# A change to a kernel

A Trainium2 kernel in Tile. Each change is traced through the code before it is run; then its result is given, and at the end why.

## The inputs

From the reference program:

~~~python
D_MODEL = 1024
BATCH = 1
SEQ = 1024
DEPTH = 1
DEC_BATCH = 8
DEC_SEQ = 8
PAST_LEN = 8192
PAGE_SIZE = 128
PLE_DIM = 256
NORM_EPS = 1e-6
GLA_HEADS = 4
GLA_DK = 64
GLA_DV = 128
GLA_KEY = GLA_HEADS * GLA_DK
GLA_VAL = GLA_HEADS * GLA_DV
GLA_GATE_RANK = 16
GLA_GATE_TEMP = 16.0
GLA_CHUNK = 16
GDN_HEADS = 4
GDN_DK = 128
GDN_DV = 128
GDN_KEY = GDN_HEADS * GDN_DK
GDN_VAL = GDN_HEADS * GDN_DV
GDN_CHUNK = 64
CONV_WIDTH = 4
CONV_CH = 2 * GDN_KEY + GDN_VAL
IN_SPLITS = (GLA_KEY, GLA_KEY, GLA_VAL, GLA_GATE_RANK, GLA_VAL,
             CONV_CH, GDN_HEADS, GDN_HEADS, GDN_VAL,
             D_MODEL, D_MODEL)
IN_COLS = sum(IN_SPLITS)
kernel_name = "hybrid_gla_gated_deltanet_decode_step"
_drawn_inputs = setup_inputs
def setup_inputs(seed: int = 0) -> dict:
    key = jax.random.key(seed)
    ks = jax.random.split(key, 24)
    f32 = jnp.float32
    nrm = lambda k, shape, scale: jax.random.normal(k, shape, f32) * scale
    dt = jnp.exp(jax.random.uniform(ks[12], (DEPTH, GDN_HEADS), f32,
                                    minval=float(np.log(1e-3)), maxval=float(np.log(1e-1))))
    return {
        "x_prompt": nrm(ks[0], (BATCH, SEQ, D_MODEL), 1.0),
        "x_sample": nrm(ks[1], (DEC_BATCH, DEC_SEQ, D_MODEL), 1.0),
        "state_gla": nrm(ks[2], (DEPTH, DEC_BATCH, GLA_HEADS, GLA_DK, GLA_DV), 0.5),
        "state_gdn": nrm(ks[3], (DEPTH, DEC_BATCH, GDN_HEADS, GDN_DK, GDN_DV), 0.5),
        "state_conv": nrm(ks[4], (DEPTH, DEC_BATCH, CONV_WIDTH - 1, CONV_CH), 1.0),
        "p_prompt": nrm(ks[5], (DEPTH, BATCH, SEQ, PLE_DIM), 1.0),
        "p_sample": nrm(ks[6], (DEPTH, DEC_BATCH, DEC_SEQ, PLE_DIM), 1.0),
        "norm_w": 1.0 + nrm(ks[7], (DEPTH, D_MODEL), 0.02),
        "w_in": nrm(ks[8], (DEPTH, D_MODEL, IN_COLS), D_MODEL ** -0.5),
        "w_gla_gate": nrm(ks[9], (DEPTH, GLA_GATE_RANK, GLA_KEY), GLA_GATE_RANK ** -0.5),
        "b_gla_gate": nrm(ks[10], (DEPTH, GLA_KEY), 0.1),
        "gla_norm_w": 1.0 + nrm(ks[11], (DEPTH, GLA_DV), 0.02),
        "conv_w": nrm(ks[13], (DEPTH, CONV_WIDTH, CONV_CH), CONV_WIDTH ** -0.5),
        "gdn_a_log": jnp.log(jax.random.uniform(ks[14], (DEPTH, GDN_HEADS), f32, minval=1.0, maxval=16.0)),
        "gdn_dt_bias": dt + jnp.log(-jnp.expm1(-dt)),
        "gdn_norm_w": 1.0 + nrm(ks[15], (DEPTH, GDN_DV), 0.02),
        "w_up_gla": nrm(ks[16], (DEPTH, GLA_VAL, D_MODEL), GLA_VAL ** -0.5),
        "w_up_gdn": nrm(ks[17], (DEPTH, GDN_VAL, D_MODEL), GDN_VAL ** -0.5),
        "w_out": nrm(ks[18], (DEPTH, D_MODEL, D_MODEL), D_MODEL ** -0.5),
        "w_ple_gate": nrm(ks[19], (DEPTH, D_MODEL, D_MODEL), D_MODEL ** -0.5),
        "w_ple": nrm(ks[20], (DEPTH, PLE_DIM, D_MODEL), PLE_DIM ** -0.5),
        "final_norm_w": 1.0 + nrm(ks[21], (D_MODEL,), 0.02),
    }
def setup_inputs(seed=0):
    import zlib
    import numpy as np
    out = dict(_drawn_inputs(seed))
    spreads = {}
    factors = {}
    for name, (base, spread) in spreads.items():
        noise = np.random.default_rng([zlib.crc32(name.encode()), seed]).standard_normal(out[name].shape)
        drawn = base * np.exp(spread * noise) if base else spread * noise
        out[name] = __import__('jax').numpy.asarray(drawn.astype(out[name].dtype))
    for name, factor in factors.items():
        out[name] = (out[name] * factor).astype(out[name].dtype)
    return out
~~~

## The kernel

This version passes the check below. Parts that the changes do not touch are left out, as marked.

~~~python
from contextlib import ExitStack
import numpy as np
import concourse.bass as bass
import concourse.tile as tile
from concourse import mybir
from concourse._compat import with_exitstack
F32 = mybir.dt.float32
F32R = mybir.dt.float32r
U8 = mybir.dt.uint8
AF = mybir.ActivationFunctionType
ALU = mybir.AluOpType
PSUM = bass.MemoryType.PSUM
DRAM = bass.MemoryType.DRAM
P = 128
NP = 1024
NS = 64
T = NP + NS
CH = [(0, 384), (384, 384), (768, 320)]
ORDER2 = (5, 6, 7, 0, 1, 2, 3, 4)
LCH = [(0, 416), (416, 416), (832, 256)]
EPS = 1e-6
NBLK = 34
NWARM = 4
UW, HW = 1116, 512
ORDER = ("h7 h3 g0 g2 h1 g1 k0 q0 a2 g3 h4 q1 k1 v0 a1 h5 q2 a0 "
         "k2 v1 g7 h0 h2 q3 k3 v2 h6 g4 g5 g6 v3 a3 b1 b0 b2 b3")
C_ID, C_NEG, C_NGS, C_SCN, C_SEL, C_SL4, C_TRI, C_TRB, C_SEG = 0, 128, 256, 320, 384, 392, 396, 524, 652
C_K, C_N = 396, 780
V_NW, V_BG, V_GLA, V_GDN, V_FW, V_CW = 0, 8, 10, 11, 12, 20
V_N = 68
B_Q, B_K, B_GDN, B_ZA, B_ZB, B_GA, B_GB = 0, 2, 4, 16, 20, 24, 32
# ... lines 32 to 34 left out
    same = (j[:, None] // 8) == (j[None, :] // 8)
# ... lines 36 to 49 left out
    def __init__(self, units, banks):
        self.free_units, self.free_banks = units, banks
        self.tasks, self.blocked = [], False
    def spawn(self, gen):
        self.tasks.append([gen, 0])
# ... lines 55 to 71 left out
    def until(self, cond):
        while not cond():
            assert self.tick(), "the side tasks wait for each other"
    def units(self, n):
        while self.free_units < n or self.blocked:
            self.blocked = True
            yield -1
        self.free_units -= n
    def banks(self, n):
        while self.free_banks < n:
            yield -1
        self.free_banks -= n
@with_exitstack
def tile_hybrid_step(ctx: ExitStack, tc: tile.TileContext, xT, pT, wmain, wv0, wv1, wup, wout, wpg, wpl, wgate,
                     pcols, rows, cst, sconv, sgla, sgdn,
                     yT, gla_p, gdn_p, conv_p, gla_s, gdn_s, conv_s):
    nc = tc.nc
    NU, NB = 20, 5
    cp = ctx.enter_context(tc.tile_pool(name="cp", bufs=1))
    wp = ctx.enter_context(tc.tile_pool(name="wp", bufs=2))
    up = ctx.enter_context(tc.tile_pool(name="up", bufs=NU))
    mp = ctx.enter_context(tc.tile_pool(name="mp", bufs=8 - NB, space=PSUM))
    rp = ctx.enter_context(tc.tile_pool(name="rp", bufs=NB, space=PSUM))
    dp = ctx.enter_context(tc.tile_pool(name="dp", bufs=1, space=DRAM))
    rec = ExitStack()
    kp = rec.enter_context(tc.tile_pool(name="kp", bufs=1))
    xp = rec.enter_context(tc.tile_pool(name="xp", bufs=1))
    sd = _Side(NU, NB)
    def unit(name, dt=F32):
        return up.tile([P, UW], dt, tag="u", name=name)
    def half(name):
        return kp.tile([P, HW], F32, tag="half", name=name, bufs=4)
    def small(name):
        return kp.tile([P, P], F32, tag="sm", name=name, bufs=13)
    def col(name, w=NS):
        return kp.tile([P, NS], F32, tag="col", name=name, bufs=8)[:, 0:w]
    def tiny(name, w=9):
        return kp.tile([P, 18], F32, tag="tiny", name=name, bufs=32)[:, 0:w]
    def wide(name):
        return up.tile([P, 416], F32, tag="wide", name=name, bufs=4)
    def xtile(name, c, dt=F32R):
        return xp.tile([P, 8, CH[c][1]], dt, tag=("xa", "xa", "xb")[c], name=name, bufs=(4, 4, 2)[c])
    def rps(name):
        return rp.tile([P, 512], F32, tag="rp", name=name)
    def mps(name):
        return mp.tile([P, 512], F32, tag="mp", name=name)
    def ufree(n=1):
        sd.free_units += n
    def bfree(n=1):
        sd.free_banks += n
    mm = nc.tensor.matmul
    V, A, G, PE = nc.vector, nc.scalar, nc.gpsimd, nc.tensor
    load = nc.sync.dma_start
    wlist, wready, wraw = [], [], []
    def w_load(raw=False):
        if wlist:
            src, n, w, hw = wlist.pop(0)
            wr = unit("wrv") if raw else wp.tile([P, 1088], F32, tag="wr", name="wr")
            wr = wr[:, :n * w].rearrange("p (k n) -> p k n", n=w)
            load(wr, src)
            wraw.append((wr, n, w, hw))
    def w_split(eng=None, more=True, ends=None):
        if wraw:
            wr, n, w, hw = wraw.pop(0)
            wh, wl = hw(n, w)
            a = A.copy(wh, wr).ins
            b = (eng or V).tensor_tensor(wl, wr, wh.bitcast(F32), op=ALU.subtract).ins
            if ends:
                after(a, ends[0])
                after(b, ends[1])
            wready.append((wh, wl))
            if more:
                w_load()
    def w_next():
        if not wready:
            w_split()
        r = wready.pop(0)
        return r
    def hw_main(n, w):
        return tuple(wp.tile([P, 1024], F32R, tag=t, name=t, bufs=3)[:, :n * w].rearrange("p (k n) -> p k n", n=w)
                     for t in ("wh", "wl"))
    def hw_unit(n, w):
        return tuple(unit(t, F32R)[:, :n * w].rearrange("p (k n) -> p k n", n=w) for t in ("wvh", "wvl"))
    def after(ins, before):
        tc.add_manual_dep(ins, before.name, mybir.DependencyInfo(mybir.DependencyClass.NoSync, mybir.DependencyReason.DATA),
                          reason="order on the engine")
    ones = cp.tile([P, P], F32, tag="ones", name="ones")
    V.memset(ones, 1.0)
    eps_t = cp.tile([P, 4], F32, tag="eps", name="eps_t")
# ... lines 161 to 163 left out
    pc = cp.tile([P, V_N], F32, tag="pc", name="pc")
# ... lines 165 to 183 left out
    def x_sq(c):
        w = CH[c][1]
        acc = None
        for i, t in enumerate(xgr[c]):
            n = t.shape[1]
            sq = unit(f"sqx{c}{i}")[:, :n]
# ... lines 190 to 197 left out
    def x_ss(c):
        w = CH[c][1]
        ps = rps(f"ssx{c}")
        mm(ps[:, :w], ones, xac[c], start=True, stop=True)
        for i in range(w // P):
            mm(ps[:, 384 + i:385 + i], xac[c][:, i * P:(i + 1) * P], ones[:, 0:1], start=True, stop=True)
        return ps
    def x_rs(c, ps):
        w, n = CH[c][1], CH[c][1] // P
        for d, s_ in ((xs[c], ps[:, :w]), (rsr[:, 3 * c:3 * c + n], ps[:, 384:384 + n])):
            A.activation(d, s_, AF.Ln, bias=eps_c, scale=1.0 / 1024)
            A.activation(d, d, AF.Exp, scale=-0.5)
    def x_raw(c, ks=range(8)):
        if c == len(xh):
            xh.append(xtile(f"xh{c}", c))
            xl.append(xtile(f"xl{c}", c))
        for k in ks:
            nw = pc[:, V_NW + k:V_NW + k + 1]
            A.mul(xh[c][:, k], xr[c][k], nw)
            V.scalar_tensor_tensor(xl[c][:, k], xr[c][k], nw, xh[c][:, k].bitcast(F32), op0=ALU.mult, op1=ALU.subtract)
    def x_scale(c):
        for k in range(8):
            V.scalar_tensor_tensor(xr[c][k], xr[c][k], pc[:, V_NW + k:V_NW + k + 1], xs[c], op0=ALU.mult, op1=ALU.mult)
    def x_split(c):
        for k in range(8):
            A.copy(xh[c][:, k], xr[c][k])
            V.tensor_tensor(xl[c][:, k], xr[c][k], xh[c][:, k].bitcast(F32), op=ALU.subtract)
    def prod(ps, w, ws, base, hi, lo, n, size=6):
        wh, wl = ws
        seq = []
        for k in range(n):
            seq += [(wh[:, base + k], hi(k)), (wh[:, base + k], lo(k)), (wl[:, base + k], hi(k))]
        for i, (l_, r_) in enumerate(seq):
            mm(ps[:, :w], l_, r_, start=i == 0, stop=i == len(seq) - 1)
            if i % size == size - 1 and i < len(seq) - 1:
                sd.tick()
    def xprod(ps, c, ws, hh, ll):
        prod(ps, hh[c].shape[2], ws, 0, lambda k: hh[c][:, k], lambda k: ll[c][:, k], 8)
    def in_block(evac, name, chunks=(0, 1, 2), ws=None):
        if ws is None:
            ws = w_next()
            w_split()
        for c in chunks:
            o, w = CH[c]
            ps = mps(f"in{name}_{c}")
            xprod(ps, c, ws, xh, xl)
            evac(c, ps, o, w)
            sd.tick()
        return ws
    wm = lambda b: (wmain[b], 8, P, hw_main)
    wlist += [wm(B_Q), wm(B_K)] + [(wv0[i], 4, 272, hw_unit) for i in range(2)]
    wlist += [(wv1[i], 4, 264, hw_unit) for i in range(2)] + [wm(B_Q + 1), wm(B_K + 1)]
# ... lines 250 to 252 left out
    ET = mybir.EngineType
# ... lines 254 to 262 left out
    for i in range(2):
        src, n, w, _ = wlist.pop(0)
        qk_r.append((src, wp.tile([P, 1088], F32, tag="wr", name="wr")[:, :n * w].rearrange("p (k n) -> p k n", n=w)))
# ... lines 266 to 270 left out
    for _ in x0:
# ... lines 272 to 274 left out
    ps = mps("wz")
# ... lines 276 to 280 left out
        for _ in x_load(c):
            pass
    rw = kp.tile([P, 8], F32, tag="rw", name="rw")
    load(rw, rows.broadcast_to([P, 8]))
    wg = [small(f"wg{hp}") for hp in range(2)]
    for hp in range(2):
        G.memset(wg[hp], 0.0)
        load(wg[hp][0:16, :], wgate[:, hp * P:(hp + 1) * P])
    K = kp.tile([P, C_K], F32, tag="K", name="K")
# ... lines 290 to 294 left out
    mk = kp.tile([P, P], U8, tag="mk", name="mk")
    mks = kp.tile([P, NS], U8, tag="mks", name="mks")
# ... lines 297 to 300 left out
    cw = kp.tile([P, 48], F32, tag="cw", name="cw")
    nwh = kp.tile([P, 2], F32, tag="nwh", name="nwh")
    nea = kp.tile([P, 4], F32, tag="nea", name="nea")
    cvp = kp.tile([P, 12, 3], F32, tag="cvp", name="cvp")
    cvs = kp.tile([P, 12, 24], F32, tag="cvs", name="cvs")
    mh = cp.tile([P, 9], F32, tag="mh", name="mh")
    qa, ka = [None] * 2, [None] * 2
    vr = [[None] * 2 for _ in range(2)]
    vrs = kp.tile([P, 2, P], F32, tag="vrs", name="vrs")
    ab = kp.tile([P, 9, 8], F32, tag="ab", name="ab")
# ... lines 311 to 313 left out
    def q_ev(hp, rs=None):
        if rs is not None:
            return lambda c, ps, o, w: V.scalar_tensor_tensor(qa[hp][:, o:o + w], ps[:, :w], 0.125, rs,
                                                              op0=ALU.mult, op1=ALU.mult)
        return lambda c, ps, o, w: A.mul(qa[hp][:, o:o + w], ps[:, :w], 0.125)
    def k_ev(hp, rs=None):
        if rs is not None:
            return lambda c, ps, o, w: V.tensor_tensor(ka[hp][:, o:o + w], ps[:, :w], rs, op=ALU.mult)
        return lambda c, ps, o, w: A.copy(ka[hp][:, o:o + w], ps[:, :w])
    def v_tiles(hf, whs, tts, dup, raw=False, lo_last=False):
        n = (272, 264)[hf]
        out = []
        for tt in tts:
            c = tt // 3
            s = slice(P * (tt % 3), P * (tt % 3) + P)
            ps = (rps if raw else mps)(f"v{tt}_{hf}")
            for k in range(8):
                a_, b_ = whs[k // 4]
# ... lines 332 to 344 left out
            if tt < 8:
                A.copy(vr[hf][tt // 4][:, (tt % 4) * 256:(tt % 4) * 256 + 256], ps[:, :256])
            else:
                A.copy(vrs[0:NS, hf], ps[0:NS, 0:P])
                A.copy(vrs[NS:P, hf], ps[NS:P, P:256])
            if hf == 0:
                A.copy(gas[tt // 4][:, (tt % 4) * P:(tt % 4) * P + 16], ps[:, 256:272])
            else:
# ... lines 353 to 355 left out
    def v_rows(tiles):
        for tt, ps in tiles:
            r = rsr[:, tt:tt + 1]
            A.mul(vr[0][tt // 4][:, (tt % 4) * 256:(tt % 4) * 256 + 256], ps[:, :256], r)
            A.mul(gas[tt // 4][:, (tt % 4) * P:(tt % 4) * P + 16], ps[:, 256:272], r)
    def dup_x():
        dup = []
        for n_, t_ in (("h", xh[2]), ("l", xl[2])):
            d_ = unit(f"dup{n_}", F32R)[:, :NP].rearrange("p (k a n) -> p k a n", k=8, a=2)
            for a in range(2):
                A.copy(d_[:, :, a], t_[:, :, 256:320].bitcast(F32))
            dup.append(d_.rearrange("p k a n -> p k (a n)"))
        return dup
    def vrow(c, h):
        return vr[h // 2][c // 4][:, (c % 4) * 256 + (h % 2) * P:(c % 4) * 256 + (h % 2) * P + P]
    def gates():
# ... lines 372 to 384 left out
        for hp in range(2):
            bg = pc[:, V_BG + hp:V_BG + hp + 1]
            for c, (o, w) in enumerate(CH):
                yield from sd.banks(1)
                ps = rps(f"gg{hp}{c}")
# ... lines 390 to 399 left out
            for c in range(9):
                s = slice(c * P, (c + 1) * P) if c < 8 else slice(NP, T)
                d0 = one_c.broadcast_to([P, P]) if c < 8 else K[:, C_SCN:C_SCN + NS]
                V.tensor_tensor_scan(bs[hp][:, s], d0, bs[hp][:, s], 0.0, op0=ALU.mult, op1=ALU.add)
                if c % 3 == 2:
                    yield 0
            done.add(f"b{hp}")
        ufree()
    def sc(name):
        return kp.tile([P, 9, 4], F32, tag=name, name=name)
    gd, dcum, ed, ned, kdl, beta, cdec = (sc(n) for n in ("gd", "dcum", "ed", "ned", "kdl", "beta", "cdec"))
    sdec = kp.tile([P, 4, 8], F32, tag="sdec", name="sdec")
    def gdn_scalars():
        A.activation(nea, rw[:, 0:4], AF.Exp)
        V.tensor_scalar(nea, nea, -1.0, None, op0=ALU.mult)
        a3 = ab[:, :, 0:4]
        t0, t1, t2, t3 = (col(f"gs{i}", 36) for i in range(4))
        v0, v3 = (t.rearrange("p (t h) -> p t h", h=4) for t in (t0, t3))
        V.tensor_tensor(v0, a3, rw[:, 4:8].unsqueeze(1).broadcast_to([P, 9, 4]), op=ALU.add)
        A.activation(t1, t0, AF.Abs)
        A.activation(t1, t1, AF.Exp, scale=-1.0)
        A.activation(beta, ab[:, :, 4:8], AF.Exp, scale=-1.0)
# ... lines 422 to 430 left out
        V.scalar_tensor_tensor(t3, t3, 1.0, t1, op0=ALU.add, op1=ALU.mult)
        V.tensor_scalar(t0, t0, 0.0, None, op0=ALU.max)
        V.scalar_tensor_tensor(t3, t3, 2.0, t0, op0=ALU.mult, op1=ALU.add)
        V.tensor_tensor(gd, v3, nea.unsqueeze(1).broadcast_to([P, 9, 4]), op=ALU.mult)
        V.tensor_scalar(beta, beta, 1.0, None, op0=ALU.add)
# ... lines 436 to 438 left out
                        sel.unsqueeze(1).broadcast_to([P, 4, 8]), op=ALU.mult)
        yield 13
        yield from sd.banks(1)
        ps = rps("gds")
        mm(ps[:, 0:32], tri, gd[:, 0:8], start=True, stop=True)
        mm(ps[:, 32:36], trb, gd[:, 8], start=True, stop=True)
        mm(ps[:, 64:96], ones, gd[:, 0:8], start=True, stop=True)
        mm(ps[:, 96:100], seg, gd[:, 8], start=True, stop=True)
        mm(ps[:, 128:160], ones[0:NS], gsel[0:NS], start=True, stop=True)
        V.tensor_copy(dcum, ps[:, 0:36].rearrange("p (t h) -> p t h", h=4))
        A.activation(ed, dcum, AF.Exp)
        V.tensor_tensor(kdl, ps[:, 64:100].rearrange("p (t h) -> p t h", h=4), dcum, op=ALU.subtract)
        A.activation(cdec, ps[:, 64:100].rearrange("p (t h) -> p t h", h=4), AF.Exp)
        A.activation(sdec, ps[:, 128:160].rearrange("p (h b) -> p h b", b=8), AF.Exp)
        bfree()
        A.activation(kdl, kdl, AF.Exp)
        V.tensor_scalar(ned, ed, -1.0, None, op0=ALU.mult)
        yield 9
        yield from sd.banks(1)
        ps = rps("dT")
        PE.transpose(ps[0:36, 0:P], dcum.rearrange("p t h -> p (t h)"), ident)
        drow = small("drow")
        A.copy(drow[0:36], ps[0:36, 0:P])
        bfree()
        load(scr_d, drow[0:36])
        done.add("sc")
    oa, ob = [None] * 4, [None] * 4
    I16 = 1.0 / 16
    def rows_out(outs, n, wcol, waits):
        N = n * len(outs)
        ssq, rst = tiny(f"ssq{outs[0][1]}", N), tiny(f"rst{outs[0][1]}", N)
        rows = [half(f"orow{tag}")[:, :n * P] for _, tag, _ in outs]
        for i, (ps, _, _) in enumerate(outs):
            for j in range(n):
                A.activation(rows[i][:, j * P:(j + 1) * P], ps[:, j * P:(j + 1) * P], AF.Square,
                             accum_out=ssq[:, n * i + j:n * i + j + 1])
        V.tensor_scalar(ssq, ssq, 1.0 / 128, EPS, op0=ALU.mult, op1=ALU.add)
        G.tensor_tensor(rst, ssq, mh[:, :N], op=ALU.pow)
        yield 0
        for i, (ps, _, _) in enumerate(outs):
            V.tensor_tensor(rows[i].rearrange("p (j v) -> p j v", v=P), ps[:, :n * P].rearrange("p (j v) -> p j v", v=P),
                            rst[:, n * i:n * i + n].unsqueeze(2).broadcast_to([P, n, P]), op=ALU.mult)
        yield waits
        for i, (ps, _, _) in enumerate(outs):
            for j in range(n):
                PE.transpose(ps[:, j * P:(j + 1) * P], rows[i][:, j * P:(j + 1) * P], ident)
        for ps, _, dst in outs:
            for p, d in dst(ps):
                A.mul(d, p, wcol)
            bfree()
    def gla(hp):
        resv["a"] = 4
        while f"b{hp}" not in done:
            yield 0
        q_, k_, b = qa[hp], ka[hp], bs[hp]
        bS = b[:, NP:T].rearrange("p (j n) -> p j n", n=8)
        qS, kS, keS = (col(f"{n}{hp}") for n in ("qS", "kS", "keS"))
        A.activation(qS, b[:, NP:T], AF.Exp, scale=I16)
        A.activation(kS, b[:, NP:T], AF.Exp, scale=-I16)
        V.tensor_tensor(keS.rearrange("p (j n) -> p j n", n=8), bS[:, :, 7:8].broadcast_to([P, 8, 8]), bS, op=ALU.subtract)
        A.activation(keS, keS, AF.Exp, scale=I16)
        dec = tiny(f"dec{hp}", 16)
        A.activation(dec[:, 0:8], b[:, :NP].rearrange("p (j n) -> p j n", n=P)[:, :, P - 1], AF.Exp, scale=I16)
        A.activation(dec[:, 8:16], bS[:, :, 7], AF.Exp, scale=I16)
        V.tensor_tensor(qS, qS, q_[:, NP:T], op=ALU.mult)
        V.tensor_tensor(kS, kS, k_[:, NP:T], op=ALU.mult)
        V.tensor_tensor(keS, keS, k_[:, NP:T], op=ALU.mult)
        yield 4
        Sprev = None
        yield from sd.units(2)
        oa[2 * hp], oa[2 * hp + 1] = unit(f"oa{2 * hp}"), unit(f"oa{2 * hp + 1}")
        for hf in range(2):
            t0 = 512 * hf
            def blk(t, n, o=t0):
                return t[:, o:o + 512].rearrange("p (j n) -> p j n", n=n)
            yield from sd.units(2)
            E1, E2 = unit(f"E1{hp}{hf}"), unit(f"E2{hp}{hf}")
            QD, KD, X2, X3 = E1[:, 0:512], E1[:, 512:1024], E2[:, 0:512], E2[:, 512:1024]
            V.tensor_tensor(blk(KD, 32, 0), blk(b, 32), blk(b, 32)[:, :, 15:16].broadcast_to([P, 16, 32]), op=ALU.subtract)
            A.activation(QD, KD, AF.Exp, scale=I16)
            A.activation(KD, KD, AF.Exp, scale=-I16)
            V.tensor_tensor(QD, QD, q_[:, t0:t0 + 512], op=ALU.mult)
            yield 0
            V.tensor_tensor(KD, KD, k_[:, t0:t0 + 512], op=ALU.mult)
            for X, n in ((X2, 32), (X3, 64)):
                m = 512 // (2 * n)
# ... lines 525 to 528 left out
                A.activation(X, X, AF.Exp, scale=I16)
                V.tensor_tensor(XX[:, :, 0:n], XX[:, :, 0:n], blk(k_, 2 * n)[:, :, 0:n], op=ALU.mult)
                V.tensor_tensor(XX[:, :, n:2 * n], XX[:, :, n:2 * n], blk(q_, 2 * n)[:, :, n:2 * n], op=ALU.mult)
                yield 2
            yield from sd.units(1)
            at = unit(f"att{hp}{hf}")
            G.memset(at[:, :1024], 0.0)
            yield 1
            yield from sd.banks(2)
            pa = [rps(f"att{hp}{hf}{h2}") for h2 in range(2)]
            rows = [slice(64 * h2, 64 * h2 + 64) for h2 in range(2)]
            for o in range(0, 512, P):
                for ps, r in zip(pa, rows):
                    mm(ps[:, o:o + P], KD[r, o:o + P], QD[r, o:o + P], start=True, stop=True)
            for o in range(0, 512, 64):
                i = o % P
                for ps, r in zip(pa, rows):
                    mm(ps[i:i + 32, o + 32:o + 64], X2[r, o:o + 32], X2[r, o + 32:o + 64], start=True, stop=True)
            for o in range(0, 512, P):
                for ps, r in zip(pa, rows):
                    mm(ps[0:64, o + 64:o + P], X3[r, o:o + 64], X3[r, o + 64:o + P], start=True, stop=True)
            yield 0
            for h2, ps in enumerate(pa):
                V.copy_predicated(at[:, h2 * 512:(h2 + 1) * 512].rearrange("p (j t) -> p j t", t=P),
                                  mk.unsqueeze(1).broadcast_to([P, 4, P]), ps.rearrange("p (j t) -> p j t", t=P))
                bfree()
                yield 0
            ufree(2)
            yield from sd.units(2)
            QK, RS = unit(f"QK{hp}{hf}"), unit(f"RS{hp}{hf}")
            qe, ke, kr, S = QK[:, 0:512], QK[:, 512:1024], RS[:, 0:512], RS[:, 512:1024]
            A.activation(qe, b[:, t0:t0 + 512], AF.Exp, scale=I16)
            V.tensor_tensor(blk(ke, P, 0), blk(b, P)[:, :, P - 1:P].broadcast_to([P, 4, P]), blk(b, P), op=ALU.subtract)
            A.activation(ke, ke, AF.Exp, scale=I16)
            V.tensor_tensor(ke, ke, k_[:, t0:t0 + 512], op=ALU.mult)
            V.tensor_tensor(qe, qe, q_[:, t0:t0 + 512], op=ALU.mult)
            yield 2
            yield from sd.banks(1)
            ps = rps(f"kr{hp}{hf}")
            for j in range(4):
                PE.transpose(ps[:, j * P:(j + 1) * P], ke[:, j * P:(j + 1) * P], ident)
            A.copy(kr, ps)
            yield 2
            for j in range(4):
                c = 4 * hf + j
                for h2 in range(2):
                    r = slice(64 * h2, 64 * h2 + 64)
                    mm(ps[r, j * P:(j + 1) * P], kr[:, j * P + 64 * h2:j * P + 64 * h2 + 64], vrow(c, 2 * hp + h2),
                       start=True, stop=True)
            for j in range(4):
                c = 4 * hf + j
                Sc, pj = S[:, j * P:(j + 1) * P], ps[:, j * P:(j + 1) * P]
                if c == 0:
                    V.tensor_copy(Sc, pj)
                else:
                    Sp = S[:, (j - 1) * P:j * P] if j else Sprev[:, 1024 - P:1024]
                    V.scalar_tensor_tensor(Sc, Sp, dec[:, c:c + 1], pj, op0=ALU.mult, op1=ALU.add)
            bfree()
            yield 6
            yield from sd.banks(2)
            po = [rps(f"o{2 * hp + h2}{hf}") for h2 in range(2)]
            for h2, ps in enumerate(po):
                for j in range(4):
                    mm(ps[:, j * P:(j + 1) * P], at[:, h2 * 512 + j * P:h2 * 512 + (j + 1) * P],
                       vrow(4 * hf + j, 2 * hp + h2), start=j == 0, stop=False)
            for j in range(4):
                if hf + j > 0:
                    for ps, r in zip(po, rows):
                        Sp = S[r, (j - 1) * P:j * P] if j else Sprev[r, 1024 - P:1024]
                        mm(ps[:, j * P:(j + 1) * P], qe[r, j * P:(j + 1) * P], Sp, start=False, stop=j == 3)
            yield 0
            yield from rows_out([(ps, f"a{2 * hp + h2}{hf}", lambda pt, d=oa[2 * hp + h2][:, t0:t0 + 512]: [(pt, d)])
                                 for h2, ps in enumerate(po)], 4, nwh[:, 0:1], 8)
            yield 0
            if hf == 0:
                ufree(2)
            else:
                ufree(4)
            Sprev = RS
        if hp == 1:
            del resv["a"]
        load(gla_p[hp], Sprev[:, 1024 - P:1024])
        att_s, kem, km = small(f"attS{hp}"), small(f"kem{hp}"), small(f"km{hp}")
        for t in (att_s, kem, km):
            G.memset(t, 0.0)
        S0 = [half(f"S0a{hp}{g}")[:, :512] for g in range(2)]
        for g in range(2):
            load(S0[g].rearrange("p (b v) -> p b v", v=P), sgla[hp, :, 4 * g:4 * g + 4])
        qm = half(f"qm{hp}")[:, :256]
        G.memset(qm, 0.0)
        for g in range(2):
            V.tensor_copy(qm[:, g * P:(g + 1) * P].rearrange("p (b i) -> p b i", i=8)[:, 0:16:5],
                          qS[:, 32 * g:32 * g + 32].rearrange("p (b i) -> p b i", i=8))
        for h2 in range(2):
            r = slice(64 * h2, 64 * h2 + 64)
            V.tensor_copy(kem[r, r], keS[r])
            V.tensor_copy(km[r, r], kS[r])
        yield from sd.banks(1)
        ps = rps(f"attS{hp}")
        mm(ps[:, 0:NS], km, qS, start=True, stop=True)
        PE.transpose(ps[:, 128:256], kem, ident)
        for h2 in range(2):
            r = slice(64 * h2, 64 * h2 + 64)
            V.copy_predicated(att_s[r, r], mks[r], ps[r, 0:NS])
        kmr = small(f"kmr{hp}")
        A.copy(kmr, ps[:, 128:256])
        bfree()
        yield 9
        yield from sd.banks(1)
        po = rps(f"oS{hp}")
        mm(po[:, 0:P], att_s, vrs[:, hp], start=True, stop=False)
        for b_ in range(4):
            for h2 in range(2):
                r = slice(64 * h2, 64 * h2 + 64)
                for g in range(2):
                    o = 64 * h2 + 32 * g
                    mm(po[o:o + 32, 0:P], qm[r, g * P + 32 * b_:g * P + 32 * b_ + 32], S0[g][r, b_ * P:(b_ + 1) * P],
                       start=False, stop=b_ == 3)
        yield from rows_out([(po, f"aS{hp}", lambda pt: [(pt[:, 64 * i:64 * i + 64], oa[2 * hp + i][:, NP:T])
                                                         for i in range(2)])], 1, nwh[:, 0:1], 8)
        for g in range(2):
            vb = half(f"vb{hp}{g}")[:, :512]
            V.tensor_tensor(vb.rearrange("p (b v) -> p b v", v=P), vrs[:, hp].unsqueeze(1).broadcast_to([P, 4, P]),
                            sel[:, 4 * g:4 * g + 4].unsqueeze(2).broadcast_to([P, 4, P]), op=ALU.mult)
            S0v = S0[g].rearrange("p (b v) -> p b v", v=P)
            V.tensor_tensor(S0v, S0v, dec[:, 8 + 4 * g:12 + 4 * g].unsqueeze(2).broadcast_to([P, 4, P]), op=ALU.mult)
            yield 4
            yield from sd.banks(1)
            ps = rps(f"dSS{hp}{g}")
            mm(ps, kmr, vb, start=True, stop=True)
            V.tensor_tensor(S0[g], S0[g], ps, op=ALU.add)
            bfree()
            load(gla_s[hp, :, 4 * g:4 * g + 4], S0v)
        ufree(5)
        done.add(f"gla{hp}")
    gscr = {i: dp.tile([P, T], F32, tag=f"gs{i}", name=f"gscr{i}") for i in items if i[0] in "gh"}
    scr_a = [dp.tile([NBLK, 1024], F32, tag=f"scra{h}", name=f"scra{h}") for h in range(4)]
    scr_b = [dp.tile([NBLK, 1024], F32, tag=f"scrb{h}", name=f"scrb{h}") for h in range(4)]
    scr_d = dp.tile([36, P], F32, tag="scrd", name="scrd")
    scr_dv = scr_d.rearrange("(c h) t -> h c t", h=4)
    cb, cv, kqs, kts, sss, sks, resv = {}, {}, {}, {}, {}, {}, {}
    def conv_in(kind, h):
        ci = kind * 4 + h
        cond = lambda: not sd.blocked and sd.free_units >= 2 + sum(resv.values())
        sd.until(cond)
        sd.free_units -= 2
        R = unit(f"R{kind}{h}")
        S = R[:, 1027:1115].rearrange("p (b i) -> p b i", i=11)
        G.memset(R[:, 0:3], 0.0)
        load(S[:, :, 0:3], sconv[:, ci].rearrange("p (b i) -> p b i", i=3))
        def ev(c, ps, o, w):
            if c < 2:
                A.copy(R[:, 3 + o:3 + o + w], ps[:, :w])
            else:
                A.copy(R[:, 771:1027], ps[:, 0:256])
                A.copy(S[:, :, 3:11], ps[:, 256:320].rearrange("p (b i) -> p b i", i=8))
        in_block(ev, f"g{kind}{h}")
        sd.spawn(conv_rest(kind, h, R, S))
    def conv_rest(kind, h, R, S):
        ci = kind * 4 + h
        n = 1112
        D = unit(f"D{kind}{h}")
        V.tensor_copy(cvp[:, ci], R[:, 1024:1027])
        V.tensor_copy(cvs[:, ci].rearrange("p (b i) -> p b i", i=3), S[:, :, 8:11])
# ... lines 693 to 703 left out
        else:
# ... lines 705 to 707 left out
            Ds = sm[:, 0:NS] if kind == 1 else sm[:, NS:P]
        V.scalar_tensor_tensor(D[:, :NP], R[:, :NP], 1.0, D[:, :NP], op0=ALU.add, op1=ALU.mult)
        Dv = D[:, 1027:1115].rearrange("p (b i) -> p b i", i=11)
        V.scalar_tensor_tensor(Ds.rearrange("p (b i) -> p b i", i=8), S[:, :, 0:8], 1.0, Dv[:, :, 0:8],
                               op0=ALU.add, op1=ALU.mult)
        yield 3
        if kind == 2:
# ... lines 715 to 717 left out
            for g in range(2):
# ... lines 719 to 726 left out
                yield 0
            ufree()
            cb[kind, h] = (R, sm)
            return
        if h not in sss:
            sss[h] = tiny(f"ss{h}", 18)
            V.memset(sss[h], 1.0)
        i = 1 - kind
        ss = sss[h]
        yield 4
        for g in range(2):
# ... lines 738 to 743 left out
            for j in range(4):
                pj = ps[:, j * P:(j + 1) * P]
                A.activation(pj, pj, AF.Square, accum_out=ss[:, 9 * i + 4 * g + j:9 * i + 4 * g + j + 1])
            bfree()
            yield 0
        if kind == 0:
            ufree()
        if (1 - kind, h) in cv:
            yield from sd.banks(1)
# ... lines 753 to 762 left out
    def gdn(h):
# ... lines 764 to 767 left out
        Gm, AT = unit(f"Gm{h}"), unit(f"AT{h}")
        load(Gm[:, :NP].rearrange("p (c t) -> p c t", t=P), scr_dv[h, 0:8].unsqueeze(0).broadcast_to([P, 8, P]))
        load(Gm[0:NS, NP:T], scr_dv[h, 8:9, 0:NS].broadcast_to([NS, NS]))
        resv[h] = 2
        yield 8
        for g in range(2):
# ... lines 774 to 777 left out
            yield 1
        V.scalar_tensor_tensor(Gm[0:NS, NP:T], Gm[0:NS, NP:T], dcum[0:NS, 8, h:h + 1], negs,
                               op0=ALU.subtract, op1=ALU.min)
        A.activation(Gm[0:NS, NP:T], Gm[0:NS, NP:T], AF.Exp)
        yield 6
        while ("s", h) not in cb or (0, h) not in cb or (1, h) not in cb:
            yield 0
        q, _ = cb[0, h]
        k, kt = cb[1, h]
        kq_s, ktS = cb["s", h], kts[h]
        ss = sss[h]
        t, rk, sk, nbr2, brk, kes, eq = (tiny(f"{n}{h}") for n in ("tk", "rk", "sk", "nbr2", "brk", "kes", "eq"))
        V.tensor_scalar(t, ss[:, 0:9], EPS, None, op0=ALU.add)
        G.tensor_tensor(rk, t, mh, op=ALU.pow)
# ... lines 792 to 798 left out
        done.add(f"sk{h}")
        ktv = kt[:, :NP].rearrange("p (c d) -> p c d", d=P)
        V.tensor_tensor(ktv, ktv, kes[:, 0:8].unsqueeze(2).broadcast_to([P, 8, P]), op=ALU.mult)
        yield 3
# ... lines 803 to 805 left out
        for g in range(5):
# ... lines 807 to 816 left out
            if g == 4:
                mm(ps[:, 0:P], kq_s, kq_s, start=True, stop=True)
                for i, f in ((0, nbr2), (1, rk)):
                    V.scalar_tensor_tensor(Cs[lo, 64 * i:64 * i + 64], ps[lo, 64 * i:64 * i + 64], f[lo, 8:9],
                                           Gm[lo, NP:T], op0=ALU.mult, op1=ALU.mult)
            bfree()
            yield 0
        ATv = AT[:, :NP].rearrange("p (c t) -> p c t", t=P)
        for j in range(4):
            r = slice(32 * j, 32 * j + 32)
# ... lines 827 to 832 left out
        B = unit(f"B{h}")[0:NBLK, :1024]
# ... lines 834 to 837 left out
        for j in range(1, 31):
            n = 31 - j
            tm = kp.tile([NBLK, 256], F32, tag="tm", name="tm", bufs=1)
# ... lines 841 to 854 left out
        X, Z = (half(f"{n}{h}")[:, :512].rearrange("p (c n) -> p c n", n=64) for n in "XZ")
        V.memset(X[0:32, :, 32:64], 0.0)
        for j in (0, 1, 2):
            r = slice(32 * j, 32 * j + 32)
            V.transpose(X[r, :, 32 * (j % 2):32 * (j % 2) + 32], ATv[r, :, r])
        ufree()
        yield 13
        yield from sd.banks(1)
        ps = rps(f"z32{h}")
# ... lines 864 to 873 left out
        ps = rps(f"x32{h}")
# ... lines 875 to 886 left out
        ps = rps(f"z64{h}")
# ... lines 888 to 894 left out
        ps = rps(f"x64{h}")
# ... lines 896 to 904 left out
        ps = rps(f"trS{h}")
# ... lines 906 to 908 left out
        bfree()
        sso = tiny(f"sso{h}")
        V.memset(sso, 1.0)
        os_ = small(f"os{h}")
        sd.spawn(gdn_sample(h, kq_s, vtS, ktS, Cs, brk, sso, os_))
        S = None
        for c in range(8):
# ... lines 916 to 931 left out
            Sn = kp.tile([P, P], F32, tag="S", name=f"S{h}{c}", bufs=3)
# ... lines 933 to 938 left out
            S = Sn
# ... lines 940 to 943 left out
        while f"smp{h}" not in done:
            yield 0
        ufree(5)
        V.scalar_tensor_tensor(sso, sso, 1.0 / 128, eq, op0=ALU.mult, op1=ALU.add)
        rst = tiny(f"rsto{h}")
        G.tensor_tensor(rst, sso, mh, op=ALU.pow)
        yield 4
        yield from sd.units(1)
        ob[h] = unit(f"ob{h}")
        for g in range(2):
            vg = vt[:, g * 512:(g + 1) * 512].rearrange("p (c v) -> p c v", v=P)
            V.tensor_tensor(vg, vg, rst[:, 4 * g:4 * g + 4].unsqueeze(2).broadcast_to([P, 4, P]), op=ALU.mult)
            yield 10
            yield from sd.banks(1)
# ... lines 958 to 961 left out
            bfree()
        V.tensor_scalar(os_, os_, rst[:, 8:9], None, op0=ALU.mult)
        yield 1
        yield from sd.banks(1)
        ps = rps(f"obS{h}")
        PE.transpose(ps[:, 0:P], os_, ident)
        A.mul(ob[h][:, NP:T], ps[:, NS:P], nwh[:, 1:2])
        bfree()
        ufree()
        done.add(f"ob{h}")
    lastpe = {}
    def gdn_sample(h, kq_s, vtS, ktS, Cs, brk, sso, os_):
        S0 = [half(f"S0b{h}{g}")[:, :512] for g in range(2)]
        S0v = [S0[g].rearrange("p (b v) -> p b v", v=P) for g in range(2)]
        lo, hi = slice(0, NS), slice(NS, P)
        for g in range(2):
            load(S0v[g], sgdn[h, :, 4 * g:4 * g + 4])
        kq = half(f"kqm{h}")[:, :512]
        G.memset(kq, 0.0)
        for c in range(4):
# ... lines 982 to 985 left out
        ps = rps(f"sa{h}")
# ... lines 987 to 1000 left out
        bfree()
        vb = half(f"vbb{h}")[lo, :512]
        V.tensor_tensor(vb.rearrange("p (b v) -> p b v", v=P), vn[lo].unsqueeze(1).broadcast_to([NS, 4, P]),
                        sel4[lo].unsqueeze(2).broadcast_to([NS, 4, P]), op=ALU.mult)
# ... lines 1005 to 1014 left out
        for g in range(2):
            V.tensor_tensor(S0[g], S0[g], pd[g], op=ALU.add)
            bfree()
            load(gdn_s[h, :, 4 * g:4 * g + 4], S0v[g])
        done.add(f"smp{h}")
    def take(n):
        sd.until(lambda: sd.free_units >= n)
        sd.free_units -= n
    take(2)
    qa[0], ka[0] = unit("qa0"), unit("ka0")
    rsr = tiny("rsr", 9)
    take(6)
    def qk_hi(j, i):
        A.copy(qk_w[j][0][:, i:i + 4], qk_r[j][1][:, i:i + 4])
    def qk_lo(j, i):
        V.tensor_tensor(qk_w[j][1][:, i:i + 4], qk_r[j][1][:, i:i + 4], qk_w[j][0][:, i:i + 4].bitcast(F32), op=ALU.subtract)
# ... lines 1031 to 1043 left out
    w_split(V)
    ufree(2)
    wv0 = [w_next(), w_next()]
    take(2)
    xs[0], xs[1] = (unit(f"rsx{c}")[:, :384] for c in range(2))
    xs[2] = wide("rsx2")[:, :320]
    for i in range(3):
        gas[i] = half(f"ga{i}")
        G.memset(gas[i], 0.0)
    vr[0] = [unit("vr00"), unit("vr01")]
    def qk(c):
        evs = []
        in_block(lambda *a: evs.append(a), "qa0", (c,), wq)
        in_block(lambda *a: evs.append(a), "ka0", (c,), wk)
        return evs
    def qk_out(c, evs):
        q_ev(0, xs[c])(*evs[0])
        k_ev(0, xs[c])(*evs[1])
# ... lines 1062 to 1072 left out
    ps = x_ss(0)
# ... lines 1074 to 1083 left out
    x_split(0)
    ufree()
    ps = x_ss(1)
    v0 = v_tiles(0, wv0, (3, 4, 5), None, True)
# ... lines 1088 to 1097 left out
    ps = x_ss(2)
    v0 += v_tiles(0, wv0, (7,), None, True)
    ufree(2)
    take(4)
    w_split(V)
    w_split(V)
    x_split(1)
    ufree(5)
    x_rs(2, ps)
    qk_out(2, evs)
# ... lines 1108 to 1113 left out
    x_split(2)
    ufree(3)
    take(2)
    dup = dup_x()
    v_tiles(1, wv_h, (1, 2, 3), None)
    v_tiles(0, wv0, (8,), dup)
    ufree(4)
    V.tensor_copy(mk, tri)
    V.tensor_scalar(mks, K[:, C_NGS:C_NGS + NS], 0.0, None, op0=ALU.is_ge)
# ... lines 1123 to 1130 left out
    v_tiles(1, wv_h, range(4, 9), dup)
    ufree(6)
    sd.spawn(gdn_scalars())
    take(2)
# ... lines 1135 to 1138 left out
    def z_block(name, o_):
        def ev(c, ps, o, w):
            t = wide(f"zt{name}{c}")
            A.activation(t[:, :w], ps[:, :w], AF.Tanh, scale=0.5)
            V.scalar_tensor_tensor(t[:, :w], t[:, :w], 1.0, ps[:, :w], op0=ALU.add, op1=ALU.mult)
            V.tensor_tensor(o_[:, o:o + w], o_[:, o:o + w], t[:, :w], op=ALU.mult)
        in_block(ev, name)
    def split_pairs(src, name):
        hi, lo = [], []
        for i, s in enumerate(src):
            a, b = unit(f"{name}h{i}", F32R), unit(f"{name}l{i}", F32R)
            hi.append(a)
            lo.append(b)
        def chunk(c):
            o, w = CH[c]
            for i, (s, a, b) in enumerate(zip(src, hi, lo)):
                A.copy(a[:, o:o + w], s[:, o:o + w])
                V.tensor_tensor(b[:, o:o + w], s[:, o:o + w], a[:, o:o + w].bitcast(F32), op=ALU.subtract)
        return hi, lo, chunk
    def gate_spill(it):
        def ev(c, ps, o, w):
            t = wide(f"gs{it}{c}")
            A.activation(t[:, :w], ps[:, :w], AF.Tanh, scale=0.5)
            load(gscr[it][:, o:o + w], t[:, :w])
        in_block(ev, f"gs{it}")
    def run_item(it):
        kind, n = it[0], int(it[1])
        if kind == "a":
            sd.until(lambda: f"gla{n // 2}" in done)
            z_block(f"za{n}", oa[n])
        elif kind == "b":
            sd.until(lambda: f"ob{n}" in done)
            z_block(f"zb{n}", ob[n])
        elif kind in "gh":
# ... lines 1173 to 1177 left out
    for it in items:
        run_item(it)
    sd.until(lambda: not sd.tasks)
    load(conv_p, cvp)
    load(conv_s, cvs)
    rec.close()
    lp = ctx.enter_context(tc.tile_pool(name="lp", bufs=1))
# ... lines 1185 to 1188 left out
    wlist += [(wout[m], 8, P, hw_main) for m in range(8)]
    wlist += [(wpl[g], 8, P, lambda n, w: tuple(unit(t, F32R)[:, :n * w].rearrange("p (k n) -> p k n", n=w)
                                                for t in ("wplh", "wpll"))) for g in range(2)]
    wlist += [(wpg[m], 8, P, hw_main) for m in [*range(8), *ORDER2[3:]]]
# ... lines 1193 to 1195 left out
    def pps(name):
        nonlocal npp
        npp += 1
        return (mps if npp % 8 in (0, 3, 6) else rps)(name)
    M = [None] * 8
    def branch(br, og, first, after=None):
        for m in range(8):
# ... lines 1203 to 1207 left out
            if first:
                M[m] = unit(f"M{m}") if m < 6 else lp.tile([P, UW], F32, tag="M", name=f"M{m}", bufs=2)
            for c, (o, w) in enumerate(LCH):
                if spilled:
                    t = lp.tile([P, 416], F32, tag="gt", name=f"gt{br}{m}{c}", bufs=3)
# ... lines 1213 to 1220 left out
                py = pps(f"py{br}{m}{c}")
                prod(py, w, us, 0, lambda k: og[0][k][:, o:o + w], lambda k: og[1][k][:, o:o + w], 4)
                d = M[m][:, o:o + w]
                if first:
# ... lines 1225 to 1230 left out
    def x_splitter(src, name):
        hh, ll = [], []
        def chunk(c):
            o, w = LCH[c]
            a, b = (lp.tile([P, 8, w], F32R, tag=("xa", "xa", "xb")[c], name=f"{name}{n}{c}", bufs=(4, 4, 2)[c]) for n in "hl")
            hh.append(a)
            ll.append(b)
            for m in range(8):
                s = src[m][:, o:o + w]
                A.copy(a[:, m], s)
                V.tensor_tensor(b[:, m], s, a[:, m].bitcast(F32), op=ALU.subtract)
        return hh, ll, chunk
    ah, al, chunk = split_pairs(oa, "oga")
    for c in range(3):
        chunk(c)
# ... lines 1246 to 1251 left out
    H = [None] * 8
    Hh, Hl, chunk = x_splitter(H, "H")
    xres = []
    for m in range(8):
# ... lines 1256 to 1261 left out
        H[m] = unit(f"H{m}")
        for c, (o, w) in enumerate(LCH):
            ps = pps(f"ho{m}{c}")
            xprod(ps, c, ws, Mh, Ml)
# ... lines 1266 to 1279 left out
    def act_tanh(t, ps):
        nonlocal tanh, exp
        tanh = A.activation(t, ps, AF.Tanh, scale=0.5).ins
        if exp is not None:
            after(tanh, exp)
            exp = None
    def final(parts, last):
        yield 0
        pss = []
        for c, r, ac in parts:
            pss.append(pps(f"ssy{c}")[:, r])
            mm(pss[-1], ones, ac, start=True, stop=True)
            yield 1
        yield from normed(parts, pss, last)
    def normed(parts, pss, last, waits=0, sizes=(2, 2, 2, 2)):
# ... lines 1295 to 1298 left out
        rss = []
        for n, (c, r, *_) in enumerate(parts):
            w = r.stop - r.start
            rs = wide(f"rsy{c}{r.start}")[:, :w]
            after(A.activation(rs, pss[n], AF.Ln, bias=eps_c, scale=1.0 / 1024).ins, exp if n else acts)
            exp = A.activation(rs, rs, AF.Exp, scale=-0.5).ins
            rss.append(rs)
        for n, (c, r, *_) in enumerate(parts):
            w, o, rs = r.stop - r.start, LCH[c][0] + r.start, rss[n]
            m0 = 0
# ... lines 1309 to 1319 left out
    acc = [lp.tile([P, 416], F32, tag="acc", name=f"acc{c}", bufs=3)[:, :w] for c, (o, w) in enumerate(LCH)]
    def embed(m, c, ws, first, last):
        o, w = LCH[c]
        hi, lo = (lambda k: ph[k][:, o:o + w]), (lambda k: pl[k][:, o:o + w])
        d = H[m][:, o:o + w]
        t, s = wide(f"et{m}{c}")[:, :w], wide(f"es{m}{c}")[:, :w]
        pg, pp = pps(f"eg{m}{c}"), pps(f"ep{m}{c}")
        if last and c == 2:
# ... lines 1328 to 1332 left out
            xprod(pg, c, ws, Hh, Hl)
            for i, r in enumerate(hs):
                mm(pss[i], ones, acc[c][:, r], start=True, stop=False)
            for i, r in enumerate(hs):
                act_tanh(t[:, r], pg[:, r])
                e = V.scalar_tensor_tensor(t[:, r], t[:, r], 1.0, s[:, r], op0=ALU.add, op1=ALU.mult).ins
# ... lines 1339 to 1342 left out
                mm(pss[i], ones, s[:, r], start=False, stop=True)
            sd.until(lambda: not sd.tasks)
            sd.spawn(normed([(c, r) for r in hs], pss, m, 0, (4, 4)))
            sd.until(lambda: not sd.tasks)
            return
        xprod(pg, c, ws, Hh, Hl)
# ... lines 1349 to 1381 left out
    def blocks(m):
        k, n = m.shape
        return m.reshape(k // P, P, n // P, P).transpose(2, 1, 0, 3)
    gdn = blocks(qkv).reshape(3, 4, P, 8, P).transpose(1, 0, 2, 3, 4).reshape(12, P, 8, P)
    wmain = np.concatenate([blocks(q_a), blocks(k_a), gdn, blocks(z_a), blocks(z_b), blocks(ga), blocks(gb)], 0)
    def vcols(m):
        return m.reshape(2, 4, P, -1).transpose(0, 2, 1, 3)
# ... lines 1389 to 1399 left out
        rows=np.concatenate([a["gdn_a_log"], a["gdn_dt_bias"]], 1), cst=_consts(),
# ... lines 1401 to 1404 left out
_OUTS = [("yT", (8, P, T)), ("gla_p", (2, P, P)), ("gdn_p", (4, P, P)), ("conv_p", (P, 12, 3)),
         ("gla_s", (2, P, 8, P)), ("gdn_s", (4, P, 8, P)), ("conv_s", (P, 12, 24))]
def _results(g):
    y = g["yT"].reshape(1024, T).T
    return (
        np.ascontiguousarray(y[:NP]).reshape(1, NP, 1024),
        np.ascontiguousarray(y[NP:]).reshape(8, 8, 1024),
        g["gla_p"].reshape(1, 1, 4, 64, P),
        g["gdn_p"].reshape(1, 1, 4, P, P),
        np.ascontiguousarray(g["conv_p"].transpose(2, 1, 0)).reshape(1, 1, 3, 1536),
        np.ascontiguousarray(g["gla_s"].transpose(2, 0, 1, 3)).reshape(1, 8, 4, 64, P),
        np.ascontiguousarray(g["gdn_s"].transpose(2, 0, 1, 3)).reshape(1, 8, 4, P, P),
        np.ascontiguousarray(g["conv_s"].reshape(P, 12, 8, 3).transpose(2, 3, 1, 0)).reshape(1, 8, 3, 1536),
    )
def kernel(**inputs):
# ... lines 1420 to 1423 left out
    for name, a in _layout(inputs).items():
        a = np.ascontiguousarray(a)
        arrays[f"in_{name}"] = a
        args.append(nc.dram_tensor(f"in_{name}", a.shape, mybir.dt.from_np(a.dtype), kind="ExternalInput").ap())
    for name, shape in _OUTS:
        args.append(nc.dram_tensor(f"out_{name}", shape, F32, kind="ExternalOutput").ap())
# ... lines 1430 to 1434 left out
~~~

## The check

Each version is built for the chip and then run in the instruction-level simulator with its race detector on. The run must end, and the outputs must be finite and agree with the reference within bounds. A version can fail by a data race, a semaphore race, a deadlock, NaN or inf, wrong values, a read of memory that it has not written, or a refusal by the build. The simulator fills memory that was never written with NaN and refuses most reads of bytes that still belong to an earlier tile. Tile gives a tile its slot at its first write; tiles of one tag take their slots in the order in which the code first writes them, while other ready work may be reordered; a deadlock over slots is found when the kernel is built.

## Change 1, to the kernel above

~~~diff
--- before.py
+++ after.py
@@ -466,23 +466,23 @@
     I16 = 1.0 / 16
     def rows_out(outs, n, wcol, waits):
         N = n * len(outs)
-        ssq, rst = tiny(f"ssq{outs[0][1]}", N), tiny(f"rst{outs[0][1]}", N)
-        rows = [half(f"orow{tag}")[:, :n * P] for _, tag, _ in outs]
-        for i, (ps, _, _) in enumerate(outs):
+        ssq, rst = tiny(f"ssq{outs[0][2]}", N), tiny(f"rst{outs[0][2]}", N)
+        rows = [r for _, r, _, _ in outs]
+        for i, (ps, *_) in enumerate(outs):
             for j in range(n):
                 A.activation(rows[i][:, j * P:(j + 1) * P], ps[:, j * P:(j + 1) * P], AF.Square,
                              accum_out=ssq[:, n * i + j:n * i + j + 1])
         V.tensor_scalar(ssq, ssq, 1.0 / 128, EPS, op0=ALU.mult, op1=ALU.add)
         G.tensor_tensor(rst, ssq, mh[:, :N], op=ALU.pow)
         yield 0
-        for i, (ps, _, _) in enumerate(outs):
+        for i, (ps, *_) in enumerate(outs):
             V.tensor_tensor(rows[i].rearrange("p (j v) -> p j v", v=P), ps[:, :n * P].rearrange("p (j v) -> p j v", v=P),
                             rst[:, n * i:n * i + n].unsqueeze(2).broadcast_to([P, n, P]), op=ALU.mult)
         yield waits
-        for i, (ps, _, _) in enumerate(outs):
+        for i, (ps, *_) in enumerate(outs):
             for j in range(n):
                 PE.transpose(ps[:, j * P:(j + 1) * P], rows[i][:, j * P:(j + 1) * P], ident)
-        for ps, _, dst in outs:
+        for ps, _, _, dst in outs:
             for p, d in dst(ps):
                 A.mul(d, p, wcol)
             bfree()
@@ -556,7 +556,8 @@
             ufree(2)
             yield from sd.units(2)
             QK, RS = unit(f"QK{hp}{hf}"), unit(f"RS{hp}{hf}")
-            qe, ke, kr, S = QK[:, 0:512], QK[:, 512:1024], RS[:, 0:512], RS[:, 512:1024]
+            qe, ke, kr = QK[:, 0:512], QK[:, 512:1024], RS[:, 0:512]
+            Ss = [RS[:, 512 + j * P:640 + j * P] for j in range(3)] + [kp.tile([P, P], F32, tag="S", name=f"Sl{hp}{hf}", bufs=3)]
             A.activation(qe, b[:, t0:t0 + 512], AF.Exp, scale=I16)
             V.tensor_tensor(blk(ke, P, 0), blk(b, P)[:, :, P - 1:P].broadcast_to([P, 4, P]), blk(b, P), op=ALU.subtract)
             A.activation(ke, ke, AF.Exp, scale=I16)
@@ -577,11 +578,11 @@
                        start=True, stop=True)
             for j in range(4):
                 c = 4 * hf + j
-                Sc, pj = S[:, j * P:(j + 1) * P], ps[:, j * P:(j + 1) * P]
+                Sc, pj = Ss[j], ps[:, j * P:(j + 1) * P]
                 if c == 0:
                     V.tensor_copy(Sc, pj)
                 else:
-                    Sp = S[:, (j - 1) * P:j * P] if j else Sprev[:, 1024 - P:1024]
+                    Sp = Ss[j - 1] if j else Sprev
                     V.scalar_tensor_tensor(Sc, Sp, dec[:, c:c + 1], pj, op0=ALU.mult, op1=ALU.add)
             bfree()
             yield 6
@@ -594,24 +595,21 @@
             for j in range(4):
                 if hf + j > 0:
                     for ps, r in zip(po, rows):
-                        Sp = S[r, (j - 1) * P:j * P] if j else Sprev[r, 1024 - P:1024]
+                        Sp = (Ss[j - 1] if j else Sprev)[r]
                         mm(ps[:, j * P:(j + 1) * P], qe[r, j * P:(j + 1) * P], Sp, start=False, stop=j == 3)
             yield 0
-            yield from rows_out([(ps, f"a{2 * hp + h2}{hf}", lambda pt, d=oa[2 * hp + h2][:, t0:t0 + 512]: [(pt, d)])
+            yield from rows_out([(ps, at[:, h2 * 512:h2 * 512 + 512], f"a{2 * hp + h2}{hf}", lambda pt, d=oa[2 * hp + h2][:, t0:t0 + 512]: [(pt, d)])
                                  for h2, ps in enumerate(po)], 4, nwh[:, 0:1], 8)
             yield 0
-            if hf == 0:
-                ufree(2)
-            else:
-                ufree(4)
-            Sprev = RS
+            ufree(3 - hf)
+            Sprev = Ss[3]
         if hp == 1:
             del resv["a"]
-        load(gla_p[hp], Sprev[:, 1024 - P:1024])
+        load(gla_p[hp], Sprev)
         att_s, kem, km = small(f"attS{hp}"), small(f"kem{hp}"), small(f"km{hp}")
         for t in (att_s, kem, km):
             G.memset(t, 0.0)
-        S0 = [half(f"S0a{hp}{g}")[:, :512] for g in range(2)]
+        S0 = [QK[:, 512 * g:512 * g + 512] for g in range(2)]
         for g in range(2):
             load(S0[g].rearrange("p (b v) -> p b v", v=P), sgla[hp, :, 4 * g:4 * g + 4])
         qm = half(f"qm{hp}")[:, :256]
@@ -644,7 +642,7 @@
                     o = 64 * h2 + 32 * g
                     mm(po[o:o + 32, 0:P], qm[r, g * P + 32 * b_:g * P + 32 * b_ + 32], S0[g][r, b_ * P:(b_ + 1) * P],
                        start=False, stop=b_ == 3)
-        yield from rows_out([(po, f"aS{hp}", lambda pt: [(pt[:, 64 * i:64 * i + 64], oa[2 * hp + i][:, NP:T])
+        yield from rows_out([(po, att_s, f"aS{hp}", lambda pt: [(pt[:, 64 * i:64 * i + 64], oa[2 * hp + i][:, NP:T])
                                                          for i in range(2)])], 1, nwh[:, 0:1], 8)
         for g in range(2):
             vb = half(f"vb{hp}{g}")[:, :512]
@@ -659,7 +657,7 @@
             V.tensor_tensor(S0[g], S0[g], ps, op=ALU.add)
             bfree()
             load(gla_s[hp, :, 4 * g:4 * g + 4], S0v)
-        ufree(5)
+        ufree(6)
         done.add(f"gla{hp}")
     gscr = {i: dp.tile([P, T], F32, tag=f"gs{i}", name=f"gscr{i}") for i in items if i[0] in "gh"}
     scr_a = [dp.tile([NBLK, 1024], F32, tag=f"scra{h}", name=f"scra{h}") for h in range(4)]
~~~

### Trace

1. The diff, hunk by hunk.
- Hunk 1: `rows_out` takes its scratch `rows` from the caller and no longer allocates `half("orow…")`; tuples grow to four fields.
- Hunk 2: `S` becomes `Ss`: three slices of `RS` and one new `kp` tile, tag "S", `bufs=3`.
- Hunks 3 and 4: the state chain and output matmuls read `Ss[j-1]` or `Sprev`; `at` becomes the scratch; `ufree(3 - hf)`; `Sprev = Ss[3]`; `S0` aliases the hf=1 `QK`.
- Hunk 5: `att_s` becomes the sample scratch.
- Hunk 6: the final `ufree(5)` becomes `ufree(6)`.

2. Tuple shapes. Both printed callers pass `(ps, rows, name, dst)`. `outs[0][2]` is the name string, and `for ps, _, _, dst in outs` unpacks four. `N` is 8 or 1, inside `tiny`'s 18 columns and `mh`'s 9. No printed line of `gdn` calls `rows_out`; part of `gdn` is left out.

3. `Ss` indices. `RS[:, 512+128j : 640+128j]` gives 512:640, 640:768, 768:896, clear of `kr = RS[:, 0:512]`. At hf=0, c=0 `tensor_copy` writes `Ss[0]`; c=1..3 read `Ss[j-1]`, written one trip earlier. At hf=1, j=0 reads `Sprev`, the tile `Sl{hp}0`, which c=3 wrote on all 128 partitions. The matmul operand `(…)[r]` is 64 partitions by 128 columns and starts on the same partition as `qe[r]`. `load(gla_p[hp], Sprev)` moves [128,128] from `Sl{hp}1`, matching `gla_p`'s (2,P,P).

4. Scratch over `at`. Is `at` still needed when Square overwrites it? Its readers are the eight `mm(…, at[:, h2*512 + j*P…], vrow…)`, traced before `rows_out`; nothing after reads the attention values. Tile tracks the write-after-read on the one tile. Square writes every column of each 512 half, the VectorE multiply rewrites them from PSUM, and the transposes read SBUF fp32. The G memset and `copy_predicated` both precede those matmuls, so the order is closed.

5. Scratch over `att_s`. Its one reader is `mm(po[:, 0:P], att_s, vrs[:, hp], start=True…)`. Square reads `po`, so it follows that group anyway. With n=1 the view is [128,128], exactly `small`'s shape.

6. `S0` over `QK`. After the loop `QK` is the hf=1 tile; the halves are `qe` (0:512) and `ke` (512:1024). `ke` is last read by the four transposes, `qe` by the `Sp` matmuls. The loads come later in the trace, are fp32 to fp32 on the sync queue, and fill 4×128 columns each. `QK` stays live until the `gla_s` stores.

7. Unit ledger, before. Taken: 2 (`oa`), then per hf 2+1+2 = 5, total 12. Freed: 2+2 (hf=0), 2+4 (hf=1), 5 = 15. The excess 3 matches `qa`, `ka`, `bs`, which `gla` reads last (`qS`, `kS`, `keS` are already computed). The non-`oa` units are 10, so the loop's own frees of 10 cover all of them. The final 5 then exceeds those three by 2. This count needs resolving.

8. Recount. The printed hf=0 frees are `ufree(2)` for E1/E2 and `ufree(2)` for `at`, `QK`, with `RS` kept. At hf=1: `ufree(2)` for E1/E2 and `ufree(4)` for `at`, `QK`, `RS0` and one more. Loop frees total 10 against 10 taken, but `RS1` is still read by the `gla_p` load, so one of the four may stand for `RS1` a single instruction early. The last 5 would be q, k, b and 2 others. Under the old code the net for a `gla` call is 15 − 12 = +3, with `oa` still held: the true release is 10 + 3 = 13, leaving 2 unexplained by the printed lines.

9. Correction to step 8. `ufree(5)` stands at the indentation of the function body and is run once per hp, so the 2 extra must be units taken elsewhere (for example the `vr` pair, two units per hp: `vr[hp]` = two units read only through `vrow(c, 2*hp+h2)`, index `h // 2 = hp`). That resolves it: q, k, b, `vr[hp][0]`, `vr[hp][1]` = 5. The old ledger is 10 + 5 = 15, exact.

10. Unit ledger, after. hf=0 end: `at0`, `QK0`, `RS0` are all dead because `Sprev` is now a "S" tile: `ufree(3)` is right. hf=1 end: `at1`, `RS1` are dead, `QK1` is kept: `ufree(2)` is right. The end frees q, k, b, two `vr` and `QK1` = 6. Total 2+3+2+2+6 = 15, unchanged. No unit is counted free before its last traced reader.

11. Tag "S", three slots, now shared with `gdn`. The shape, pool and `bufs` agree with `Sn`, so no space is added, and "half" loses users. No `_Side` counter guards the tag. Can a write wait on a slot whose release lies behind it on the same engine? `gdn` holds two at a step (old `S`, new `Sn`). `gla` holds `Sl0` from c=3 of hf=0 to the j=0 matmul of hf=1, a long span with many yields, and `Sl1` is written before that matmul, so it peaks at two.
- One `gla` holding one tile plus one `gdn` chain: three, it fits.
- `gla` writing `Sl1` while holding `Sl0`, with one `gdn` holding `S` between steps: three. If `gdn` then writes `Sn` during `yield 6`, it is the fourth. It waits for `Sl0`'s last readers, the `po` matmuls, traced later on TensorE. These depend on nothing in `gdn` except banks and queue position; the scheduler may reorder ready work, so this stalls rather than locks unless later-tag ordering closes a cycle.
- `gla(0)` and `gla(1)` together, or two `gdn` chains, would raise the count.

12. Do they overlap? `ORDER` runs `k0 q0 a2 … v0 a1`; item `a2` is fourth after the gates and waits for `gla1` in `done`, before `v0` is projected. The `gdn(0)` chain works on `vt`, the v unit, which comes from item `v0`, after `a2`. So `gla1` has finished tracing before any `Sn` can be written; `a0`, which waits for `gla0`, comes later, after `q2`, so `gla0` may overlap head 0's chain. Where each `gla` is spawned is left out. Both `gla` tasks together peak at four only if both sit between `Sl1`'s write and their `po` matmuls; the unit budget of 20 may limit that, without a printed line excluding it.

13. Weighing. Aliases, indices and the unit ledger close on printed lines. The riskiest new access is the `S0` load into `QK`, closed by its position after the last `qe` matmul and by `ufree(6)` holding the unit. The open risk is a slot deadlock on "S" found at build, possible only if four tiles are live in a cyclic order; the usual overlap needs three. The forecast is a pass, with deadlock the next most likely outcome.

Verdict before the run: it passes the check (chance of passing: 70 in 100).

### Result

The version passed the check.

## Why change 1 passed

A near version deadlocked:

~~~text
DeadlockException: Deadlock detected!
Tile qm1_2520 (needed by I-2521, InstMemset from kernel.py::616) is waiting for a slot of tag 'half' of pool 'kp' (bufs=4); all of that tag's slots are held by S0a00_2375, S0a01_2376, S0a10_2516, S0a11_2517.
Tile ing11_0_3385 (needed by I-3386, InstMatmult from kernel.py::231) is waiting for a slot of tag 'mp' of pool 'mp' (bufs=3); all of that tag's slots are held by ing01_0_3230, ing01_1_3280, ing01_2_3330.
Tile wh_3486 (needed by I-3488, InstTensorCopy from kernel.py::137) is waiting for a slot of tag 'wh' (without tag= or offset=, a tile's tag is its name) of pool 'wp' (bufs=3); all of that tag's slots are held by wh_3100, wh_3224, wh_3379.
[cut]
~~~

From that version to this one:

~~~diff
--- before.py
+++ after.py
@@ -602,5 +602,5 @@
                                  for h2, ps in enumerate(po)], 4, nwh[:, 0:1], 8)
             yield 0
-            ufree(3)
+            ufree(3 - hf)
             Sprev = Ss[3]
         if hp == 1:
@@ -610,5 +610,5 @@
         for t in (att_s, kem, km):
             G.memset(t, 0.0)
-        S0 = [half(f"S0a{hp}{g}")[:, :512] for g in range(2)]
+        S0 = [QK[:, 512 * g:512 * g + 512] for g in range(2)]
         for g in range(2):
             load(S0[g].rearrange("p (b v) -> p b v", v=P), sgla[hp, :, 4 * g:4 * g + 4])
@@ -658,5 +658,5 @@
             bfree()
             load(gla_s[hp, :, 4 * g:4 * g + 4], S0v)
-        ufree(5)
+        ufree(6)
         done.add(f"gla{hp}")
     gscr = {i: dp.tile([P, T], F32, tag=f"gs{i}", name=f"gscr{i}") for i in items if i[0] in "gh"}
~~~

The weakest place was the sample tail of `gla`. In the near version it takes five tiles of tag "half" (`bufs=4`): two `S0` tiles, then `qm`, then two `vb` tiles. `S0` is released only after `load(gla_s…, S0v)`. That load needs this task's `qm` (read by the `po` matmuls) and `vb` first.

The message shows one side of the cycle. `qm1_2520` waits for a slot, and all four are held by S0a00_2375, S0a01_2376, S0a10_2516 and S0a11_2517. Both tails are live at once. `gla(0)` likely waits for `vb`, which the code writes after `qm1`; the message is cut before it says. The deciding rule is Tile's: a tile gets its slot at its first write, in code order per tag, and the build finds the cycle. No program came out, so nothing reached a chip.

`S0 = [QK[:, 512 * g:512 * g + 512] …]` takes both states off "half". `ufree(3 - hf)` and `ufree(6)` keep `QK` counted as held until the end. Each tail now needs only one "half" tile at a time.

The original kernel had the same `half` line. There the tails likely did not overlap: units were freed at other points (2 and 4, against 3 and 3 in the near version). No run tests that reason. The simulator pass says nothing about the chip.

The trace in hindsight. The forecast was right. Steps 6 and 10 hold: `QK1` is kept, and the frees total 15. The total did not decide the outcome, since the near version's frees also total 15 (2+3+2+3+5).

Step 7's match of the excess 3 with `qa`, `ka`, `bs` is false: the two `oa` units stay held, so 5 units taken outside `gla` are freed. Step 8 is false on "leaving 2 unexplained" as a release of 13. Step 9 corrects it to 15 with the `vr` pair, but only `vr[0]`'s allocation is printed, so that part is a guess.

Step 12 suggested that the unit budget may "limit" both `gla` tasks sitting between `Sl1`'s write and their `po` matmuls. The near version's message does not test that window, but it shows both tails live together. The trace saw "half" only as losing users and missed that this loss prevents a deadlock. Step 12 also misreads `ORDER`: `a2` is third after the six opening gate items, not fourth, and the first item to wait for `gla0` is `a1`, directly after `v0`, not `a0`. Steps 11–12 rested on left-out `gdn` lines. The pass settles the "S" slot doubt for this build.

To carry over. When a change alters how interleaved tasks free units, count the tiles of each fixed-`bufs` tag that two overlapping tasks hold across yields. Check that a task still needing a slot of that tag can get one: some holder must be able to release without the waiting tile and without a tile of that tag that the code first writes after it.
